# A change to a kernel

A Trainium2 kernel in raw Bass. Each change is traced through the code before it is run; then its result is given, and at the end why.

## The inputs

From the reference program:

~~~python
D_MODEL = 1024
BATCH = 1
SEQ = 512
DEPTH = 2
N_MEM = 256
NORM_EPS = 1e-6
A_HEAD_DIM = 64
A_WIDTH = D_MODEL // 2
A_HEADS = A_WIDTH // A_HEAD_DIM
A_DECAY_LORA = 64
A_ICLR_LORA = 64
A_GATE_LORA = 128
A_COLS = 3 * A_WIDTH + A_DECAY_LORA + A_ICLR_LORA + A_GATE_LORA
A_GN_EPS = 64e-5
B_HEAD_DIM = 64
B_WIDTH = D_MODEL // 2
B_HEADS = B_WIDTH // B_HEAD_DIM
B_COLS = 4 * B_WIDTH
RET_CHUNK = 128
ROPE_BASE = 10000.0
HYB_COLS = A_COLS + B_COLS
C_HEAD_DIM = 64
C_V_DIM = 2 * C_HEAD_DIM
C_HEADS = D_MODEL // C_V_DIM
Q_BLOCK = 128
REL_BUCKETS = 32
REL_MAX_DIST = 128
X_HEADS = 4
X_HEAD_DIM = D_MODEL // X_HEADS
D_FF = 4 * D_MODEL
N_EVEN = (DEPTH + 1) // 2
N_ODD = DEPTH // 2
MEM_LEN = 256
EPS = 1e-6
NEG_INF = -1e30
FORCE_SCORE = 1e4
POOL_WIDTH = D_MODEL // 2
POOL_WINDOWS = (2, 4, 8, 16)
POOL_GROUPS = len(POOL_WINDOWS)
POOL_GROUP_DIM = POOL_WIDTH // POOL_GROUPS
DN_WIDTH = D_MODEL - POOL_WIDTH
DN_HEAD_DIM = 128
DN_HEADS = DN_WIDTH // DN_HEAD_DIM
def setup_inputs(seed=0):
    out = dict(first_inputs(seed))
    for name, value in second_inputs(seed + 1).items():
        if name != "x":
            out[name + "_2"] = value
    return out
def setup_inputs(seed=0):
    import zlib
    import numpy as np
    out = dict(_drawn_inputs(seed))
    spreads = {}
    factors = {'mem_norm_w': 8.0,
     'norm_cross_w': 8.0,
     'rwkv_w2': 5.689,
     'rwkv_ln_w': 6.351,
     'rwkv_ln_b': 4.937,
     'ret_ln_w': 5.169,
     'diff_lq1': 5.17,
     'diff_lq2': 8.0,
     'diff_ln_w': 6.114,
     'a_o_norm_2': 3.269,
     'c_ln_2': 3.265,
     'c_pe_k_2': 8.0,
     'c_pe_v_2': 2.906,
     'xa_ln_2': 8.0,
     'xa_mem_ln_2': 6.455}
    for name, (base, spread) in spreads.items():
        noise = np.random.default_rng([zlib.crc32(name.encode()), seed]).standard_normal(out[name].shape)
        drawn = base * np.exp(spread * noise) if base else spread * noise
        out[name] = jnp.asarray(drawn.astype(out[name].dtype))
    for name, factor in factors.items():
        out[name] = (out[name] * factor).astype(out[name].dtype)
    return out
~~~

## The kernel

This version passes the check below. Parts that the changes do not touch are left out, as marked.

~~~python
from contextlib import ExitStack, contextmanager
from functools import partial
import math
import numpy as np
import concourse.bass as bass
from concourse import mybir
F32 = mybir.dt.float32
F32R = mybir.dt.float32r
ACT = mybir.ActivationFunctionType
ALU = mybir.AluOpType
AX = mybir.AxisListType
P = 128
# ... lines 13 to 15 left out
KD = D // P
NT = T // P
NM = M // P
FF = 4 * D
# ... lines 20 to 27 left out
NSA_HEADS, NSA_GROUPS, HD = 16, 4, 64
CMP_LEN, CMP_STRIDE = 32, 16
N_CMP = T // CMP_STRIDE - 1
# ... lines 31 to 37 left out
def mlp_blocks(w1, w2, layer):
    G = FF // 512
# ... lines 40 to 45 left out
def weight_plan():
    plan = {}
# ... lines 48 to 84 left out
    out, at = {}, 0
# ... lines 86 to 142 left out
class Signal:
    def __init__(self, sem):
        self.sem, self.total, self.base = sem, 0, 0
# ... lines 146 to 148 left out
    def at(self, n):
        return self.base + n
class Core:
    def __init__(self, nc, ctx, dram):
# ... lines 153 to 170 left out
        self.before = self.tri[:, 0, :]
# ... lines 172 to 185 left out
    def v(self, name, col=0):
        at = self.vec_at[name][0] + col
        return self.vec[:, at:at + 1]
    @contextmanager
    def memory(self, side="left"):
        with ExitStack() as ctx:
            def sb(name, shape, dt=F32):
                self.uses[name] = self.uses.get(name, 0) + 1
                name = name if self.uses[name] == 1 else f"{name}_{self.uses[name]}"
                return ctx.enter_context(self.nc.sbuf_tensor(name, shape, dt, side=side))
# ... lines 196 to 210 left out
    def close_chain(self):
        self.block = None
        self.chain.close()
    def link(self, eng, ins, done):
        ins.then_inc(done.sem, done.up())
        eng.wait_ge(done.sem, done.total)
    def load_block(self, sp, b, source=None, width=None, at=None):
# ... lines 218 to 244 left out
class Tables:
    def __init__(self, c, signal, *loads):
        self.c, self.loads = c, loads
        self.landed = c.begin(signal)
# ... lines 249 to 251 left out
    def wait(self, eng):
        eng.wait_ge(self.landed.sem, self.landed.at(16 * len(self.loads)))
def linear(c, name, x_hi, x_lo, n_tok, forms, act_evac=None, dve_evac=None, norm=None, side=None, tables=None, beside=None, start=None):
# ... lines 255 to 257 left out
        w = width // KD
        n = w // P if form == "T" else n_tok // P
        shapes.append((form, w, tile, n))
        tile += n
# ... lines 262 to 271 stand in the diff
        parts = [range(KD * i // n, KD * (i + 1) // n) for i in range(n)]
        pe_side = {n: side.sums, n + 1: side.spread_roots}
        act_side = {n: side.roots.root}
        dve_side = {n: side.roots.refine}
        for i, part in enumerate(parts):
            act_side[i], act_side[n + 1 + i] = partial(side.squares, part), partial(side.hi_parts, part)
            dve_side[i], dve_side[n + 1 + i] = partial(side.add_squares, part), partial(side.apply, part)
    late = norm and norm.late
    with c.stage("linear_tile_taken", "linear_tile_scaled") as (block, taken, scaled):
        if beside:
            beside.tiles_taken = taken
        if norm:
            norm.emit(block, None if blocks[0][0] else blocks[0])
        if side:
            @block.sync
            def _(sp):
                side.load(sp)
            @block.gpsimd
            def _(pool):
                side.lo_parts(pool)
        @block.sync
        def _(sp):
            if start:
                start.sp(sp)
            if tables:
                tables.issue(sp)
            for i, b in enumerate(blocks):
                c.load_ahead(sp, b[0] + 1 + RAW)
                if beside:
                    beside.sp(sp, i)
        @block.tensor
        def _(pe):
            for i, ((b, _, _), (form, w, t0, n)) in enumerate(zip(blocks, shapes)):
# ... lines 305 to 307 left out
                for j in range(n):
# ... lines 309 to 320 left out
                    if start and t < 4:
                        start.pe_bank(pe, t)
                    for n_m, (a, x) in enumerate(products):
                        if start and t == 0 and n_m % 3 == 0:
                            start.pe_input(pe, n_m // 3)
                        if norm and t == 0 and n_m % 3 == 0:
                            norm.parts.wait_hi(pe, n_m // 3)
                        elif norm and t == 0 and n_m % 3 == 2:
                            norm.parts.wait_lo(pe, n_m // 3)
                        mm = pe.matmul(out, a, x, start=n_m == 0, stop=n_m == len(products) - 1)
# ... lines 331 to 336 stand in the diff
                    beside.pe(pe, i)
        def scale(dve, t, j, form, w):
            dve.wait_ge(c.tile_done.sem, first_tile + t + 1)
            dve.wait_ge(norm.row_ready.sem, norm.row_ready.at(1))
# ... lines 341 to 345 left out
        def work(eng, split, evac, side_steps, late_steps, scale, beside_step, start_step=None):
            for i, (form, w, t0, n) in enumerate(shapes):
                following = blocks[i][0] + 1
                if following < len(c.blocks) and not (late and i == 1):
                    split(eng, following, c.blocks[following][2])
                if late and i == 0:
                    if start_step:
                        start_step(eng)
                    late_steps[0](eng)
                    split(eng, following + 1, c.blocks[following + 1][2])
                    late_steps[1](eng)
                if side and side.plan and i in side_steps:
                    side_steps[i](eng)
                scale_first = late and scale and evac and i == len(shapes) - 1
                for t in range(t0, t0 + n) if scale_first else ():
                    scale(eng, t, t - t0, form, w)
                for t in range(t0, t0 + n):
                    if late and scale and not scale_first:
                        scale(eng, t, t - t0, form, w)
                    if evac:
                        if late:
                            eng.wait_ge(scaled.sem, scaled.at(t + 1))
                        else:
                            eng.wait_ge(c.tile_done.sem, first_tile + t + 1)
                        evac(eng, t, c.ps[:, t % 4, :], taken)
                if i in side_steps and not side.plan:
                    side_steps[i](eng)
                if beside_step:
                    beside_step(eng, i)
# ... lines 375 to 382 left out
class InverseRoots:
    def __init__(self, c, sums, dim, eps, col):
        self.c, self.sums, self.dim, self.eps = c, sums, dim, eps
        self.var, self.std, self.r, self.half, self.rstd = (col[:, i, :] for i in range(5))
        self.summed, self.var_ready, self.root_ready, self.step, self.ready = \
            (c.begin(n) for n in ("sum_ready", "var_ready", "root_ready", "root_step", "rstd_ready"))
# ... lines 389 to 400 left out
class TokenRoots:
    def __init__(self, c, name, sums, dim, eps, col, turn=0):
        self.c, self.sums, self.dim, self.eps, self.turn = c, sums, dim, eps, turn
        self.var, self.std, self.r, self.half, self.rstd = col
        open_signal = c.counter if turn else c.begin
        self.var_ready, self.root_ready, self.step = (open_signal(f"{name}_{part}") for part in ("var_ready", "root_ready", "root_step"))
    def variance(self, dve):
        dve.tensor_scalar(self.var, self.sums, 1.0 / self.dim, self.eps, ALU.mult, ALU.add).then_inc(self.var_ready.sem, self.var_ready.up())
# ... lines 409 to 418 left out
class Parts:
    def __init__(self, c, src, weight, hi, lo, name="x"):
        self.c, self.src, self.weight, self.hi, self.lo = c, src, weight, hi, lo
        self.hi_ready, self.lo_ready = c.begin(f"{name}_hi_ready"), c.begin(f"{name}_lo_ready")
# ... lines 423 to 432 left out
        ins.then_inc(self.lo_ready.sem, self.lo_ready.up())
    def wait_hi(self, pe, k):
        pe.wait_ge(self.hi_ready.sem, self.hi_ready.at(k + 1))
# ... lines 436 to 442 stand in the diff
        super().__init__(c, c.hT, weight, sb("t_x_hi", [P, KD, T], F32R), sb("t_x_lo", [P, KD, T], F32R))
# ... lines 444 to 450 stand in the diff
            sb = self.scope.__enter__()
            self.room = sb("a_x_hi", [P, KD, T], F32R), sb("a_x_lo", [P, KD, T], F32R), sb("a_both", [P, KD])
        else:
            self.scope, self.room = place.scope, place.room
        hi, lo, self.both = self.room
        self.pair = pair
        super().__init__(c, c.hT, (lambda k: self.both[:, k:k + 1]) if pair else weight, hi, lo, "next_x" if place else "x")
        self.both_ready = c.begin("faded")
# ... lines 459 to 466 left out
class Squares:
    def __init__(self, c):
        self.c, self.scope = c, c.memory("right")
        self.room = self.scope.__enter__()("a_square", [P, 3, T])
        self.total = self.room[:, 0, :]
        self.made, self.added = c.begin("square_ready"), c.begin("square_added")
# ... lines 473 to 483 left out
class Added:
    def __init__(self, c, ahead):
        self.c, self.ahead = c, ahead
# ... lines 487 to 493 left out
    def sp(self, sp, i):
        pass
# ... lines 496 to 499 left out
    def act(self, act, i):
        added = self.tiles_taken
        for t in (2 * i, 2 * i + 1):
            if t < Ahead.EARLY:
                act.wait_ge(added.sem, added.at(t + 1))
                self.ahead.hi_part(act, t)
                self.ahead.squares.square(act, t)
class Norm:
    POOL, plan = 3, None
    def __init__(self, c, src, n_tok, weight, out_hi, out_lo, buf, col, source=None, row=None, ahead=None):
        self.late, self.row, self.ahead = row is not None, row, ahead
        self.c, self.src, self.weight, self.hi, self.lo, self.buf, self.source = c, src, weight, out_hi, out_lo, buf, source
        self.n_tok, self.col, self.tiles_taken = n_tok, col, None
# ... lines 513 to 534 left out
    def sums(self, pe, added=KD - 1):
# ... lines 536 to 539 left out
    def spread_roots(self, pe):
# ... lines 541 to 544 left out
    def lo_part(self, eng, k, done):
        eng.wait_ge(self.hi_ready.sem, self.hi_ready.at(k + 1))
        eng.tensor_tensor(self.lo[:, k, :], self.buf[:, k, 0:self.n_tok], self.hi[:, k, :].bitcast(F32), ALU.subtract).then_inc(done.sem, done.up())
# ... lines 548 to 574 left out
    def late_products(self, pe, t):
        if t == 1:
            pe.wait_ge(self.c.tables.sem, 48)
            self.sums(pe)
        elif t == 2:
            self.spread_roots(pe)
# ... lines 581 to 602 left out
            self.opening(dve)
    def emit_parts(self, block, first):
        c, done = self.c, self.ahead.EARLY if self.ahead else 0
        @block.scalar
# ... lines 607 to 612 stand in the diff
        def _(dve):
            for k in range(done, KD):
                self.parts.lo_part(dve, k)
    def emit_whole(self, block):
# ... lines 617 to 631 left out
        def _(pe):
            self.sums(pe)
            self.spread_roots(pe)
# ... lines 635 to 638 left out
class SquaredNorm(Norm):
    def __init__(self, c, ahead, col, row):
        super().__init__(c, c.hT, T, None, ahead.hi, ahead.lo, ahead.squares.room, col, row=row, ahead=ahead)
        self.tiles_taken = c.counter("linear_tile_taken")
# ... lines 643 to 648 left out
    def late_products(self, pe, t):
        if t == 0:
            self.sums(pe, 1)
        elif t == 1:
            self.spread_roots(pe)
class FinalNorm:
    def __init__(self, c, norm, weight, sum_taken, taken, out):
        self.c, self.norm, self.weight, self.taken, self.out = c, norm, weight, taken, out
        self.sum_taken = lambda k: sum_taken.at(taken + k + 1)
        self.residual = sum_taken
        self.squared, self.added, self.summed, self.spread, self.applied, self.stored = \
            (c.begin(n) for n in ("kk_ready", "kk_summed", "mean_ready", "spread", "normed", "out_stored"))
        col = norm.col
        self.roots = TokenRoots(c, "ret", c.ps[:, 0, 0:NT], D, EPS, [col[:, i, :] for i in range(5)])
    def place(self, k):
        return self.norm.buf[:, 1 + (k - 1) % 2 if k else 0, :]
    def square(self, act, k):
        act.wait_ge(self.residual.sem, self.sum_taken(k))
# ... lines 667 to 700 left out
class DoubleNorm(Norm):
    def __init__(self, c, n_tok, first_weight, ahead, buf, buf2, col, row, row1):
        super().__init__(c, c.hT, n_tok, None, ahead.hi, ahead.lo, buf, col, row=row, ahead=ahead)
        self.first_weight, self.buf2, self.row1 = first_weight, buf2, row1
        n = n_tok // P
        self.r12, self.ratio = col[:, 11, 0:n], col[:, 12, 0:n]
        self.cols = [[col[:, 5 * m + i, 0:n] for i in range(5)] for m in range(2)]
# ... lines 708 to 759 left out
class Split:
    late = False
    def __init__(self, c, src, hi, lo):
        self.c, self.src, self.hi, self.lo = c, src, hi, lo
# ... lines 764 to 773 left out
HT = T // 2
FIRST, SECOND = slice(0, HT), slice(HT, T)
class MixedTokens:
    def __init__(self, c, x_hi, x_lo, sb, scratch):
        self.c, self.x = c, scratch
        self.t_hi, self.t_lo = ([sb(f"mlp_t_{part}{i}", [P, 4, HT], F32R)[:, :, :] for i in range(3)] for part in ("hi", "lo"))
        self.scaled, self.made, self.hi_ready, self.lo_ready = (c.begin(n) for n in ("scaled", "tokens_mixed", "mixed_hi_ready", "mixed_lo_ready"))
        low, high = slice(0, 4), slice(4, 8)
        self.t1, self.t3, self.t2, self.t4 = (scratch[:, k, q] for k, q in ((low, FIRST), (low, SECOND), (high, SECOND), (high, FIRST)))
        self.kept = [self.t1, self.t3, self.t2, self.t4]
        self.parts = [*zip(self.t_hi, self.t_lo), (x_hi[:, low, SECOND], x_lo[:, low, SECOND])]
        plain = lambda k, q: (x_hi[:, k, q], x_lo[:, k, q])
        self.operands = {"b11": plain(low, FIRST), "b21": plain(high, FIRST), "b22": plain(high, SECOND),
                         "t1": self.parts[0], "t3": self.parts[1], "t2": self.parts[2], "t4": self.parts[3]}
    def scale(self, act, tiles, weight):
        for k in tiles:
# ... lines 790 to 802 left out
        self.mix(dve, self.t4, self.t4, self.t2)
    def hi_part(self, act, n):
        act.wait_ge(self.made.sem, self.made.at(n + 1))
        act.activation(self.parts[n][0], self.kept[n], ACT.Copy).then_inc(self.hi_ready.sem, self.hi_ready.up())
# ... lines 807 to 813 stand in the diff
    tile0 = c.tile_done.total
    ends = [2, 4]
    for g in range(G - 1):
        ends += [ends[-1] + n for n in (5, 7, 11, 15)]
# ... lines 818 to 821 left out
    with c.memory() as sb:
        x_hi, x_lo = c.ahead.hi, c.ahead.lo
        norm = SquaredNorm(c, c.ahead, sb("norm_col", [P, 5, NT]), sb("norm_row", [P, T])[:, :])
# ... lines 825 to 829 left out
        sums = [sb("mlp_sum", [P, 2, HT])[:, :, :], room[:, 4:6, FIRST], room[:, 6:8, FIRST]]
        stream = c.dram["weights"][off0:off0 + len(blocks) * P * BW].rearrange("(b p w) -> b p w", p=P, w=BW)
        with c.stage("relu_ready", "u_ready", "u_hi_ready", "u_lo_ready", "sum_taken", "step_hi_made", "step_lo_made", "weights_mixed",
                     "copied", "products_added") as \
                (block, relu_ready, u_ready, u_hi_ready, u_lo_ready, sum_taken, step_hi, step_lo, weights_mixed, copied, added):
            norm.emit(block)
            mixed = MixedTokens(c, x_hi, x_lo, sb, room)
            ahead = Ahead(c, *following, place=c.ahead) if following else None
            ending = FinalNorm(c, norm, *final[:1], sum_taken, 8 * (G - 1), *final[1:]) if final else None
# ... lines 839 to 850 left out
            def groups(eng, group, counts):
# ... lines 852 to 866 left out
            def weights_landed(eng, at, n):
                b = b0 + n(1)
                eng.wait_ge(c.landed[b % RAW].sem, at(lambda g: 16 * ((b0 + n(g)) // RAW + 1)))
            @block.scalar
            def _(act):
# ... lines 872 to 935 left out
                for n in range(2):
                    if n == 1 and b0 + 4 * G < len(c.blocks):
                        c.make_hi(act, b0 + 4 * G, c.blocks[b0 + 4 * G][2])
                    if ahead:
                        if n == 0:
                            ahead.wait_combined(act)
                        for k in ((0, 1, 2), (3, 4, 5, 6))[n]:
                            act.wait_ge(sum_taken.sem, sum_taken.at(8 * (G - 1) + k + 1))
# ... lines 944 to 949 left out
            def _(dve):
# ... lines 951 to 985 left out
                def sum_part(at, t, ends_at):
                    dve.wait_ge(c.tile_done.sem, at(lambda g: tile0 + ends_at(g) + t + 1))
                    dve.tensor_tensor(c.hT[:, t, :], c.hT[:, t, :], c.ps[:, 4 + t % 4, :], ALU.add).then_inc(sum_taken.sem, 1)
# ... lines 989 to 1073 left out
            def _(pe):
# ... lines 1075 to 1122 left out
                def back(g, at, n, before):
                    for j in range(2):
# ... lines 1125 to 1127 left out
                        for i in range(4):
                            if j:
                                pe.wait_ge(sum_taken.sem, at(lambda g: sum_taken.at(8 * g + i + 1)))
                            elif before:
                                pe.wait_ge(sum_taken.sem, at(lambda g: sum_taken.at(8 * g - 4 + i + 1)))
# ... lines 1133 to 1144 left out
                back(G - 1, lambda f: f(G - 1), lambda g: 4 * g + 2, True)
                if ending:
                    ending.finish_pe(pe, lambda pe: pe.wait_ge(added.sem, added.at(7 * (G - 1))))
            if ending:
# ... lines 1149 to 1158 stand in the diff
    def evac(act, t, psum, done):
        act.activation(dst[:, t, :], psum[:, 0:dst.shape[2]], ACT.Copy, scale=scale).then_inc(done.sem, done.up())
    return evac
class QuarterNorm(Norm):
    def __init__(self, c, weight, buf, col):
        super().__init__(c, c.hT, T, weight, None, None, buf, col)
        low, high = slice(0, 4), slice(4, 8)
        self.x11, self.x12, self.x21, self.x22 = (buf[:, k, q] for k, q in ((low, FIRST), (low, SECOND), (high, FIRST), (high, SECOND)))
# ... lines 1167 to 1183 left out
    def sp(self, sp, i):
        pass
    def pe(self, pe, i):
        pass
    def act(self, act, i):
        for t in (2 * i, 2 * i + 1):
            act.wait_ge(self.tiles_taken.sem, self.tiles_taken.at(t + 1))
            self.squares((t,), act)
    def dve(self, dve, i):
# ... lines 1193 to 1199 stand in the diff
               5: self.mix_others, 6: partial(self.lo_quarters, (3, 4)), 7: partial(self.lo_quarters, (5,))}
        return pe, act, dve
    def lo_parts(self, pool):
        pass
    def normalise(self, dve, tiles):
        dve.wait_ge(self.spread.sem, self.spread.at(1))
        for k in tiles:
# ... lines 1207 to 1240 left out
def linear_by_quarters(c, name, quarters, out, tiles_taken, kv_tiles):
# ... lines 1242 to 1250 left out
    first_product, sums = quarters.x12[:, 0:2, :], [quarters.x12[:, 2:4, :], quarters.x21[:, 0:2, :], quarters.x21[:, 2:4, :]]
    with c.stage("step_hi_made", "step_lo_made", "weights_mixed", "copied", "products_added") as (block, step_hi, step_lo, weights_mixed, copied, added):
# ... lines 1253 to 1261 left out
        def landed(eng, b):
            eng.wait_ge(c.landed[b % RAW].sem, 16 * (b // RAW + 1))
# ... lines 1264 to 1271 left out
        def _(act):
# ... lines 1273 to 1285 left out
            for n in range(units):
# ... lines 1287 to 1296 left out
                following = tops[n] + 2
# ... lines 1298 to 1300 left out
        def _(dve):
# ... lines 1302 to 1329 left out
            for n in range(units):
# ... lines 1331 to 1351 left out
                following = tops[n] + 2
# ... lines 1353 to 1385 left out
def output_and_cross(c, sb, out_name, y, cross):
# ... lines 1387 to 1417 left out
    c.ahead = Ahead(c, mlp_weight)
    c.ahead.squares = Squares(c)
    added = Added(c, c.ahead)
    linear(c, name + "_o", x_hi, x_lo, T, ["T"] * 4, dve_evac=added.evac, beside=added, start=o_ready)
class MemoryReady:
    def __init__(self, c, norm):
        self.norm, self.taken = norm, c.counter("linear_tile_taken")
        self.tiles = self.taken.total
        self.hi, self.lo_pool, self.lo_dve = norm.hi_ready.total, norm.lo_pool.total, norm.lo_dve.total
    def parts(self, eng):
        eng.wait_ge(self.norm.hi_ready.sem, self.hi)
        eng.wait_ge(self.norm.lo_pool.sem, self.lo_pool)
        eng.wait_ge(self.norm.lo_dve.sem, self.lo_dve)
    def pe_bank(self, pe, t):
        pe.wait_ge(self.taken.sem, self.tiles - 3 + t)
    def sp(self, sp):
        pass
    def pe_input(self, pe, k):
        if k == 0:
            self.parts(pe)
    def act(self, act):
        self.parts(act)
        act.wait_ge(self.taken.sem, self.tiles)
class HeadsReady:
    def __init__(self, exp_ready, turned_taken, o_lo_ready, last):
        self.exp_ready, self.turned_taken, self.o_lo_ready, self.last = exp_ready, turned_taken, o_lo_ready, last
    def pe_bank(self, pe, t):
        if t < 2:
            pe.wait_ge(self.exp_ready.sem, self.exp_ready.at(self.last + t))
        else:
            pe.wait_ge(self.turned_taken.sem, self.turned_taken.at(self.last + t - 2))
    def sp(self, sp):
        pass
    def pe_input(self, pe, k):
# ... lines 1452 to 1457 stand in the diff
    def wait(self, eng):
        eng.wait_ge(self.gated.sem, self.gated.at(4))
    def sp(self, sp):
        self.wait(sp)
    def act(self, act):
        self.wait(act)
    def pe_bank(self, pe, t):
        pass
    def pe_input(self, pe, k):
        pass
# ... lines 1468 to 1477 left out
        S = lambda n: c.ps[:, n % 2, :].rearrange("p (i m) -> p i m", m=M)
# ... lines 1479 to 1576 left out
def head_norm(c, y, n, heads, dim, eps, buf, center=False, gain=None, gate=None, out=None, early=None):
# ... lines 1578 to 1580 left out
    with c.memory() as sb, c.stage("mean_ready", "centered", "square_ready", "rstd_spread", "norm_ready", "gated") as \
# ... lines 1582 to 1629 left out
        def _(dve):
            roots.refine(dve)
            for j in range(n):
# ... lines 1633 to 1635 left out
                if gain:
                    ins = dve.scalar_tensor_tensor(y[:, j, :], y[:, j, :], gain(j), c.ps[:, 4 + j % 4, :], ALU.mult, ALU.mult)
# ... lines 1638 to 1643 left out
def diff_mixer(c, cross):
    H, lam_init = 8, 0.8 - 0.6 * math.exp(-0.3)
    with c.memory() as sb:
        o = sb("d_o", [P, H, T])
        gain = sb("d_gain", [P, 1])
        with c.memory() as sb2:
            qT, kT = sb2("d_qT", [P, H, T]), sb2("d_kT", [P, H, T])
            v = sb2("d_v", [P, NT, D])
            bias = sb2("d_bias", [P, H, T])
            neg_lam = sb2("d_neg_lam", [P, 1])
# ... lines 1654 to 1659 left out
                    b, i = divmod(t - 16, NT)
                    ins = act.activation(v[:, i, 256 * b:256 * b + 256], psum[:, 0:256], ACT.Copy)
                ins.then_inc(done.sem, done.up())
            with c.memory() as sb3:
# ... lines 1664 to 1670 stand in the diff
class DiffTables:
    FLIPS = 7
    def __init__(self, c, sb, bias, neg_lam, gain, H, lam_init):
        self.c, self.bias, self.neg_lam, self.gain, self.H, self.lam_init = c, bias, neg_lam, gain, H, lam_init
        self.bucket, self.table, self.rows, self.flip = sb("d_bucket", [33, T + P]), sb("d_table", [33, H]), sb("d_rows", [H, T + P]), sb("d_flip", [P, P])
        self.lam4 = sb("d_lam4", [P, 4, HD])
        self.lam_dot, self.lam_exp = sb("d_lam_dot", [P, 2]), sb("d_lam_exp", [P, 2])
        self.row_set, self.table_landed, self.rows_ready, self.rows_copied, self.rows_stored, self.bias_landed, self.flipped, self.taken_act, \
            self.taken_dve, self.lam_prod, self.lam_dot_ready, self.lam_exp_ready, self.lam_ready = \
            (c.begin(n) for n in ("mask_row_set", "table_landed", "rows_ready", "rows_copied", "rows_stored", "bias_landed", "bias_flipped",
                                  "bias_taken_act", "bias_taken_dve", "lam_prod_ready", "lam_dot_ready", "lam_exp_ready", "lam_ready"))
    def sp(self, sp, i):
# ... lines 1683 to 1689 left out
        elif i == 4:
# ... lines 1691 to 1694 left out
            sp.dma_start(self.bias[:, :, :], mirrored).then_inc(self.bias_landed.sem, self.bias_landed.up(16))
    def pe(self, pe, i):
# ... lines 1697 to 1702 left out
        elif i >= self.FLIPS and 2 * (i - self.FLIPS) < self.H:
# ... lines 1704 to 1710 left out
            for n in range(2):
                pe.matmul(c.ps[:, 6 + n, :], self.flip[:, :], self.bias[:, h + n, :], start=True, stop=True).then_inc(self.flipped.sem, self.flipped.up())
    def act(self, act, i):
        c = self.c
        if i == 2:
            for n in range(2):
                act.wait_ge(self.rows_ready.sem, self.rows_ready.at(n + 1))
                act.activation(self.rows[:, 320 * n:320 * n + 320], c.ps[0:self.H, 6 + n, 0:320], ACT.Copy).then_inc(self.rows_copied.sem, self.rows_copied.up())
        elif i == 4:
            act.wait_ge(self.lam_dot_ready.sem, self.lam_dot_ready.at(1))
            act.activation(self.lam_exp[:, :], self.lam_dot[:, :], ACT.Exp).then_inc(self.lam_exp_ready.sem, self.lam_exp_ready.up())
        elif i >= self.FLIPS and 2 * (i - self.FLIPS) < self.H:
            h = 2 * (i - self.FLIPS)
            act.wait_ge(self.flipped.sem, self.flipped.at(h + 1))
            act.activation(self.bias[:, h, :], c.ps[:, 6, :], ACT.Copy).then_inc(self.taken_act.sem, self.taken_act.up())
    def dve(self, dve, i):
        c = self.c
        if i == 0:
            dve.memset(self.table[32:33, :], MASKED).then_inc(self.row_set.sem, self.row_set.up())
            dve.tensor_scalar(self.gain[:, :], c.v("diff_ln_w"), 1.0 - self.lam_init, None, ALU.mult).then_inc(self.lam_ready.sem, self.lam_ready.up())
# ... lines 1731 to 1738 left out
        elif i >= self.FLIPS and 2 * (i - self.FLIPS) < self.H:
            h = 2 * (i - self.FLIPS) + 1
            dve.wait_ge(self.flipped.sem, self.flipped.at(h + 1))
            dve.tensor_copy(self.bias[:, h, :], c.ps[:, 7, :]).then_inc(self.taken_dve.sem, self.taken_dve.up())
def diff_core(c, sb, qT, kT, v, y, bias, neg_lam, gain, H):
# ... lines 1744 to 1751 left out
    sums, col = sb("d_sums", [P, NT * H]), sb("d_col", [P, 5, NT * H])
    by_head = lambda ap: ap.rearrange("p (h e) -> p h e", e=P)
    BATCHES = (slice(0, 3 * H), slice(3 * H, 4 * H))
    with c.stage("scores_ready", "logits_ready", "exp_ready", "inv_ready", "ratio_ready", "attn_ready", "turned",
# ... lines 1756 to 1814 left out
        def _(act):
# ... lines 1816 to 1838 left out
            def take_back(m):
                dst, src = back(m)
                act.wait_ge(turned_back.sem, turned_back.at(m + 1))
                act.activation(dst, src, ACT.Copy, scale=gain[:, :]).then_inc(back_act.sem, back_act.up())
# ... lines 1843 to 1860 left out
        def _(dve):
# ... lines 1862 to 1886 left out
            def take_back(m):
                dst, src = back(m)
                dve.wait_ge(turned_back.sem, turned_back.at(m + 1))
                dve.tensor_scalar(dst, src, gain[:, :], None, ALU.mult).then_inc(back_dve.sem, back_dve.up())
# ... lines 1891 to 2016 left out
class RwkvKeys:
    def __init__(self, c, sb, sh, a, kk, lw, cum, e, f, lora, rest, chunk_decay, mixed, tables):
        self.c, self.sh, self.k, self.gd, self.a, self.kk, self.lw, self.cum, self.e, self.f = c, sh, sh[:, 4:8, :], sh[:, 13, :], a, kk, lw, cum, e, f
        self.lora, self.rest, self.chunk_decay, self.mixed, self.tables = lora, rest, chunk_decay, mixed, tables
        self.pick, self.spreads = sb("r_head_pick", [P, 4, 8]), sb("r_head_spread", [8, 4, P])
        self.head_tables = Tables(c, "head_tables_landed", (self.pick[:, :, :], "head_pick"), (self.spreads[:, :, :], "head_spread"))
        self.var, self.std, self.root0, self.half = (e[0:8, n, :] for n in range(4))
        self.inv = self.std
        self.tanh, self.lora_done, self.sigmoid, self.squared, self.summed, self.var_ready, self.root, self.step, self.inv_ready, self.spread, \
            self.factor, self.exp_ready = \
            (c.begin(n) for n in ("tanh_ready", "lora_done", "sigmoid_ready", "kk_ready", "kk_summed", "kk_var_ready", "kk_root_ready", "step",
                                  "inv_ready", "spread", "gained", "exp_ready"))
    def sp(self, sp, i):
        if i == 0:
            self.head_tables.issue(sp)
    def pe(self, pe, i):
        c = self.c
        if i in (1, 2):
            if i == 1:
                self.tables.wait(pe)
                pe.wait_ge(c.tables.sem, 48)
# ... lines 2038 to 2046 left out
        elif i == 3:
            self.head_tables.wait(pe)
# ... lines 2049 to 2057 left out
    def act(self, act, i):
# ... lines 2059 to 2064 left out
        elif i in (1, 2):
            for n, j in enumerate((2 * i - 2, 2 * i - 1)):
                act.wait_ge(self.lora_done.sem, self.lora_done.at(2 * j + 2))
                act.activation(self.lw[:, j, :], c.ps[:, 4 + 2 * n, :], ACT.Sigmoid, bias=c.v("rwkv_w0", j)).then_inc(sigmoid.sem, sigmoid.up())
                act.activation(self.a[:, j, :], c.ps[:, 5 + 2 * n, :], ACT.Sigmoid, bias=c.v("rwkv_a0", j)).then_inc(sigmoid.sem, sigmoid.up())
# ... lines 2070 to 2087 left out
    def dve(self, dve, i):
        c, step, exp_ready = self.c, self.step, self.exp_ready
        if i == 2:
            dve.wait_ge(c.tables.sem, 48)
# ... lines 2092 to 2115 left out
def rwkv_mixer(c, y):
    y_a = y[:, 0:4, :]
    with c.memory() as sb:
        sh = sb("r_sh", [P, 14, T])
        lora, g2 = sb("r_lora", [P, HALF]), sb("r_g2", [P, HALF])
        tables = Tables(c, "lora_landed", (lora[:, :], "rwkv_lora"), (g2[:, :], "rwkv_g2"))
# ... lines 2122 to 2127 left out
        with c.memory() as sb2:
            x_hi, x_lo = sb2("r_x_hi", [P, KD, T], F32R), sb2("r_x_lo", [P, KD, T], F32R)
            PAD = 2
# ... lines 2131 to 2245 left out
def rwkv_chunks(c, sb, r, k, a, kk, tok_a, tok_b, tok_k, tok_v, chunk_decay, work, spare, free):
    H = 8
# ... lines 2248 to 2393 left out
class Rotary:
    def __init__(self, c, tables, q, k, rotary, swap, xi, zeta, other, kz, qx):
        self.c, self.tables, self.q, self.k, self.rotary, self.swap, self.xi, self.zeta = c, tables, q, k, rotary, swap, xi, zeta
        self.other, self.kz, self.qx = other, kz, qx
        self.swapped, self.part, self.rotated, self.turned, self.kz_ready = (c.begin(n) for n in ("swapped", "sin_part", "rotated", "turned", "kz_ready"))
    def sp(self, sp, i):
        pass
    def act(self, act, i):
        pass
    def pe(self, pe, i):
        c, taken = self.c, self.c.signals["linear_tile_taken"]
        if i == 2:
            self.tables.wait(pe)
# ... lines 2407 to 2426 left out
    def dve(self, dve, i):
        if i == 2:
            self.tables.wait(dve)
# ... lines 2430 to 2438 left out
def retention_mixer(c, y_b, early, gate_done):
    H = 8
    with c.memory() as sb:
# ... lines 2442 to 2444 left out
        tables = Tables(c, "ret_tables_landed", (rotary[:, :, :], "rotary"), (swap[:, :], "swap"), (dmat[:, :, :], "ret_dmat"),
# ... lines 2446 to 2470 left out
        sums, col = sb("t_sums", [P, NT, H]), sb("t_col", [P, NT, 5, H])
# ... lines 2472 to 2474 left out
        with c.stage("scores_done", "weighted", "update_done", "faded", "state_ready", "state_set", "o_done", "square_ready", "sum_ready", "normed", "turned", "gated") as \
# ... lines 2476 to 2535 left out
            def _(dve):
# ... lines 2537 to 2557 left out
                def sum_squares(p):
                    dve.wait_ge(square_ready.sem, square_ready.at(p + 1))
                    dve.tensor_reduce(sums[:, p, :], by_head(square[:, p % 2, :]), AX.X, ALU.add).then_inc(summed.sem, summed.up())
# ... lines 2561 to 2584 left out
class Pooling:
    PAD = 16
    def __init__(self, c, y_pool, u, s1, s2, inv, edge, w, norm):
        self.c, self.x, self.u, self.s1, self.s2, self.inv, self.edge, self.w, self.norm = c, y_pool, u, s1, s2, inv, edge, w, norm
        self.tables = Tables(c, "nsa_tables_landed", (inv[:, :, :], "pool_inv"), (w[:, :, :], "pool_w"))
        self.step, self.x_ready, self.done, self.scaled = (c.begin(n) for n in ("step", "x_ready", "y_done", "scaled"))
    def sp(self, sp, i):
        if i == 1:
            self.tables.issue(sp)
    def pe(self, pe, i):
        if i == 5:
            self.tables.wait(pe)
# ... lines 2597 to 2599 left out
    def act(self, act, i):
        if i == 6:
            for g in range(4):
                act.wait_ge(self.done.sem, self.done.at(g + 1))
                act.activation(self.x[:, g, :], self.c.ps[:, 4 + g, :], ACT.Copy, scale=self.c.v("a_pool_scale_2", g)).then_inc(self.scaled.sem, self.scaled.up())
    def dve(self, dve, i):
# ... lines 2606 to 2616 left out
        if i == 4:
            self.tables.wait(dve)
# ... lines 2619 to 2626 left out
def pool_delta_mixer(c, y):
    H, W = 4, 4
    y_dn = y[:, 4:8, :]
    with c.memory() as sb:
# ... lines 2631 to 2634 left out
        with c.memory() as sb2:
            x_hi, x_lo = c.ahead.hi, c.ahead.lo
            RING, PAD = 3, Pooling.PAD
            pad = sb2("g_pad", [P, RING, W - 1 + T])
            u, sums = sb2("p_u", [P, 4, PAD + T]), sb2("p_sums", [P, 2 * 4 * (PAD + T)])
# ... lines 2640 to 2676 left out
            linear(c, "pool_delta", x_hi, x_lo, T, ["T"] * 11, act_evac=evac, dve_evac=convolve, norm=norm,
                   beside=Pooling(c, y[:, 0:4, :], u, s1, s2, inv, edge, pool_w, norm))
# ... lines 2679 to 2707 left out
def delta_prepare(c, sb, ab, q, k, v, d, d_beta, tok_w, tok_v, tok_k, chunk_decay, carry, q_root):
    H, N = 4, T // CH
# ... lines 2710 to 2722 left out
    with c.stage("tables_landed", "act_step", "step", "square_ready", "sum_ready", "spread", "norm_ready", "turned", "turned_taken", "cols_done", "copied",
# ... lines 2724 to 2781 left out
        def _(act):
# ... lines 2783 to 2789 left out
            act.activation(soft[:, :], soft[:, :], ACT.Ln, bias=1.0).then_inc(act_step.sem, act_step.up())
# ... lines 2791 to 2840 left out
def delta_chunks(c, sb, work, q, tT, attnT, u0, wT, tok_w, tok_v, tok_k, chunk_decay, carry, q_root, o_buf, gate, y):
    H = 4
# ... lines 2843 to 2872 left out
    square, sums, col = sb("g_square", [P, 2, 2, P]), sb("g_sums", [P, 2 * T // CH]), sb("g_o_col", [P, 5, 2 * T // CH])
# ... lines 2874 to 2884 left out
        at = lambda hh: slice(P * hh, P * hh + P)
# ... lines 2886 to 2994 left out
def nsa_mixer(c, cross):
    with c.memory() as sb:
        q = sb("n_q", [P, 8, T])
        with c.memory() as sb2:
            kvc = sb2("n_kvc", [P, NSA_GROUPS + 1, T])
            ks, kw = sb2("n_ks", [P, NSA_GROUPS, T]), sb2("n_kw", [P, NSA_GROUPS, T])
            vs, vw = sb2("n_vs", [P, NT, 256]), sb2("n_vw", [P, NT, 256])
            gates, gates_by_token = sb2("n_gates", [P, NT, 48]), sb2("n_gates_by_token", [48, T])
            ckT, cv = sb2("n_ckT", [P, NSA_GROUPS * N_CMP]), sb2("n_cv", [P, 256])
            half = (slice(0, 64), slice(64, 128))
            w1, w2, any_key, dist = sb2("n_w1", [P, CMP_LEN, P]), sb2("n_w2", [P, 2, HD]), sb2("n_any", [P, NT]), sb2("n_dist", [P, T])
            inv_slope = sb2("n_inv_slope", [P, NSA_HEADS // 2])
            tables = Tables(c, "nsa_tables_landed", (w1[:, :, :], "cmp_w1"), (w2[:, :, :], "cmp_w2"), (any_key[:, :], "cmp_any"),
                            (dist[:, :], "neg_dist"), (inv_slope[:, :], "nsa_inv_slope"), (kvc[:, NSA_GROUPS, 0:CMP_LEN], "cmp_pe"))
            with c.stage("rows_cleared") as (block, cleared):
                @block.vector
                def _(dve):
                    dve.memset(kvc[:, NSA_GROUPS, :], 0.0).then_inc(cleared.sem, cleared.up())
            def evac(act, t, psum, done):
                if t < 4:
                    kind, pair = divmod(t, 2)
                    for s in range(2):
                        ins = act.activation(kvc[half[kind], 2 * pair + s, :], psum[half[s], :], ACT.Copy)
                elif t < 12:
                    ins = act.activation(q[:, t - 4, :], psum, ACT.Copy, scale=HD ** -0.5)
                elif t == 12:
                    ins = act.activation(gates_by_token[:, :], psum[0:48, :], ACT.Sigmoid)
# ... lines 3022 to 3029 left out
                ins.then_inc(done.sem, done.up())
            cprobT = w1[:, :, :].rearrange("p (j l) d -> p j (l d)", j=NSA_HEADS // 2)
            with c.memory() as sb3:
# ... lines 3033 to 3039 stand in the diff
            nsa_core(c, sb2, q, ks, kw, vs, vw, gates, cprobT, cv, slots, dist, inv_slope)
        output_and_cross(c, sb, "c_out", q, cross)
class Compressed:
    def __init__(self, c, sb, tables, w1, w2, any_key, kvc, q, gates, gates_by_token, ckT, cv, cprobT):
        self.c, self.tables, self.w1, self.w2, self.any_key, self.kvc, self.q = c, tables, w1, w2, any_key, kvc, q
        self.gates, self.gates_by_token, self.ckT, self.cv, self.cprobT = gates, gates_by_token, ckT, cv, cprobT
# ... lines 3046 to 3057 left out
    def sp(self, sp, i):
        if i == 0:
            self.bias_table.issue(sp)
    def pe(self, pe, i):
        c, n, taken = self.c, self.n, self.tiles_taken
        if i == 2:
            self.tables.wait(pe)
            pe.wait_ge(taken.sem, taken.at(4))
            for l in range(CMP_LEN):
                for b in range(2):
                    rows = slice(64 * b, 64 * b + 64)
                    mm = pe.matmul(c.ps[:, 4 + b, 0:n + N_CMP].rearrange("p (g c) -> p g c", c=N_CMP), self.w1[rows, l, :],
                                   self.kvc[rows, :, l:l + CMP_STRIDE * (N_CMP - 1) + 1:CMP_STRIDE], start=l == 0, stop=l == CMP_LEN - 1)
                    if l == CMP_LEN - 1:
                        mm.then_inc(self.hidden_done.sem, self.hidden_done.up())
        elif i == 3:
            pe.wait_ge(self.hidden_ready.sem, self.hidden_ready.at(2))
            for s in range(2):
                pe.matmul(c.ps[64 * s:64 * s + 64, 6, 0:n], self.w2[:, 0, :], self.hidden[:, 0, :], start=True, stop=True)
# ... lines 3077 to 3098 left out
        elif i in (8, 9):
# ... lines 3100 to 3116 left out
    def act(self, act, i):
# ... lines 3118 to 3124 left out
        elif i == 3:
            act.wait_ge(self.cmp_done.sem, self.cmp_done.at(1))
            act.activation(self.ckT[:, :], c.ps[:, 6, 0:n], ACT.Copy).then_inc(self.cmp_taken.sem, self.cmp_taken.up())
            for s in range(2):
                rows = slice(64 * s, 64 * s + N_CMP)
                act.activation(self.cv[rows, :], c.ps[rows, 7, 0:256], ACT.Copy).then_inc(self.cmp_taken.sem, self.cmp_taken.up())
# ... lines 3131 to 3135 left out
        elif i in (8, 9):
# ... lines 3137 to 3140 left out
    def dve(self, dve, i):
# ... lines 3142 to 3145 left out
        elif i == 6:
            self.bias_table.wait(dve)
# ... lines 3148 to 3173 left out
        elif i in (8, 9):
# ... lines 3175 to 3178 left out
def nsa_core(c, sb, q, ks, kw, vs, vw, gates, cprobT, cv, slots, dist, inv_slope):
# ... lines 3180 to 3185 left out
    at = lambda s, m: slice(2 * m + s, 2 * m + s + 1)
    with c.stage("q_scaled", "scores_ready", "logits_ready", "exp_ready", "inv_ready", "probs_ready", "turned",
# ... lines 3188 to 3249 left out
        def take_turned(eng, n, parity, taken):
            for y, (s, m) in enumerate(pieces):
                if y % 2 == parity:
                    piece, w = 4 * n + y, P * (units[n][1] + 1)
                    eng.wait_ge(turned.sem, turned.at(piece + 1))
                    if n >= 2:
                        eng.wait_ge(o_ready.sem, o_ready.at(n - 1))
# ... lines 3257 to 3317 left out
def program(nc, dram, stop=99):
    with ExitStack() as ctx:
        c = Core(nc, ctx, dram)
        c.source, c.tables = c.begin("source_landed"), c.begin("tables_landed")
        landed = c.tables
# ... lines 3323 to 3332 left out
        def cross(l, mem_name, mem_weight, mem_at, weight, at, mlp_weight):
            return l, mem_name, lambda k: c.v(mem_weight, mem_at + k), lambda k: c.v(weight, at + k), lambda k: c.v(mlp_weight, at + k)
        def vectors(name):
            at, n = c.vec_at[name]
# ... lines 3337 to 3347 stand in the diff
        for step in steps[stop] if isinstance(stop, slice) else steps[:stop]:
            step()
def pack_weights(inputs):
    parts = []
# ... lines 3352 to 3367 left out
def pack_inputs(inputs):
    tiles = lambda a: np.ascontiguousarray(a[0].T.reshape(KD, P, -1).transpose(1, 0, 2))
# ... lines 3370 to 3372 left out
    arrays["x"] = tiles(inputs["x"])
    arrays["mem"] = tiles(inputs["mem"])
    arrays["mem_2"] = tiles(inputs["mem_2"])
# ... lines 3376 to 3382 left out
    w1 = [inputs[n][0].reshape(CMP_LEN, HD, P).transpose(1, 0, 2) for n in ("c_w1_k_2", "c_w1_v_2")]
    arrays["cmp_w1"] = np.concatenate(w1)
# ... lines 3385 to 3387 left out
def build(nc, shapes, stop=99):
    dram = {}
    for name, shape in shapes.items():
        dram[name] = nc.dram_tensor(f"in_{name}", shape, F32, kind="ExternalInput").ap()
    dram["bias_rows"] = nc.dram_tensor("bias_rows", (8, T + P), F32, kind="Internal").ap()
    dram["out"] = nc.dram_tensor("out_h", (P, KD, T), F32, kind="ExternalOutput").ap()
# ... lines 3394 to 3403 left out
~~~

## The check

Each version is built for the chip and then run in the instruction-level simulator with its race detector on. The run must end, and the outputs must be finite and agree with the reference within bounds. A version can fail by a data race, a semaphore race, a deadlock, NaN or inf, wrong values, a read of memory that it has not written, or a refusal by the build. The simulator fills memory that was never written with NaN and refuses most reads of bytes that still belong to an earlier tile.

## Change 1, to the kernel above

~~~diff
--- before.py
+++ after.py
@@ -262,10 +262,10 @@
     first_tile = c.tile_done.total
     for _, _, t0, n in shapes:
         c.tiles_end.append(first_tile + t0 + n)
-    pe_side, act_side, dve_side = {}, {}, {}
+    pe_side, pe_tiles, act_side, dve_side = {}, {}, {}, {}
     if side and side.plan:
         side.start()
-        pe_side, act_side, dve_side = side.plan()
+        pe_tiles, act_side, dve_side = side.plan()
     elif side:
         side.start()
         n = (len(blocks) - 2) // 2
@@ -331,6 +331,8 @@
                     mm.then_inc(c.tile_done.sem, c.tile_done.up())
                     if late:
                         norm.late_products(pe, t)
+                    if t in pe_tiles:
+                        pe_tiles[t](pe)
                 if i in pe_side:
                     pe_side[i](pe)
                 if beside:
@@ -436,7 +438,7 @@
     def wait_lo(self, pe, k):
         pe.wait_ge(self.lo_ready.sem, self.lo_ready.at(k + 1))
 class EarlyParts(Parts):
-    EARLY = KD
+    EARLY, source_done = KD, None
     def __init__(self, c, weight):
         self.scope = c.memory("right")
         sb = self.scope.__enter__()
@@ -444,7 +446,7 @@
     def close(self):
         self.scope.__exit__(None, None, None)
 class Ahead(Parts):
-    EARLY = KD - 1
+    EARLY, source_done = KD - 1, None
     def __init__(self, c, weight, pair=None, place=None):
         if place is None:
             self.scope = c.memory("right")
@@ -607,6 +609,8 @@
         def _(act):
             if self.tiles_taken:
                 act.wait_ge(self.tiles_taken.sem, self.tiles_taken.at(KD))
+            elif self.ahead and self.ahead.source_done:
+                self.ahead.source_done.act(act)
             for k in range(done, KD):
                 self.parts.hi_part(act, k)
         @block.vector
@@ -807,7 +811,7 @@
     def lo_part(self, dve, n):
         dve.wait_ge(self.hi_ready.sem, self.hi_ready.at(n + 1))
         dve.tensor_tensor(self.parts[n][1], self.kept[n], self.parts[n][0].bitcast(F32), ALU.subtract).then_inc(self.lo_ready.sem, self.lo_ready.up())
-def mlp(c, name, following=None, final=None):
+def mlp(c, name, following=None, final=None, chained=False):
     G = FF // 512
     blocks = c.where[name]
     b0, off0, _ = blocks[0]
@@ -1149,10 +1153,13 @@
                 @block.sync
                 def _(sp):
                     ending.finish_sp(sp)
-    c.close_chain()
+    if not chained:
+        c.close_chain()
     c.ahead.squares.close()
     if following:
         c.ahead = ahead
+        if chained:
+            c.ahead.source_done = PerceptronDone(sum_taken, 8 * G)
     else:
         c.ahead.close()
 def tile_evac(dst, scale=1.0):
@@ -1193,7 +1200,7 @@
         if i:
             self.add_squares((2 * i - 2, 2 * i - 1), dve)
     def plan(self):
-        pe = {0: self.sums, 1: self.spread_roots}
+        pe = {2: self.sums, 4: self.spread_roots}
         act = {1: self.roots.root, 3: partial(self.hi_quarters, (0,)), 4: partial(self.hi_quarters, (1, 2)), 6: partial(self.hi_quarters, (3, 4)),
                7: partial(self.hi_quarters, (5,))}
         dve = {0: partial(self.add_squares, (6, 7)), 1: self.roots.refine, 2: self.first_tiles, 3: self.second_tiles, 4: self.mix_first,
@@ -1452,6 +1459,20 @@
         pe.wait_ge(self.o_lo_ready.sem, self.o_lo_ready.at(2 * (k // 2) + 2))
     def act(self, act):
         pass
+class PerceptronDone:
+    def __init__(self, sum_taken, tiles):
+        self.sum_taken, self.tiles = sum_taken, sum_taken.at(tiles)
+    def wait(self, eng):
+        eng.wait_ge(self.sum_taken.sem, self.tiles)
+    def sp(self, sp):
+        self.wait(sp)
+    def act(self, act):
+        self.wait(act)
+    def pe_bank(self, pe, t):
+        if t == 1:
+            self.wait(pe)
+    def pe_input(self, pe, k):
+        pass
 class GateDone:
     def __init__(self, gated):
         self.gated = gated
@@ -1664,7 +1685,8 @@
                 x_hi, x_lo = c.ahead.hi, c.ahead.lo
                 linear(c, "diff", x_hi, x_lo, T, ["T"] * 8 + ["N"] * 4, act_evac=evac,
                        norm=Norm(c, c.hT, T, None, x_hi, x_lo, o, sb3("norm_col", [P, 5, NT]), row=sb3("norm_row", [P, T])[:, :], ahead=c.ahead),
-                       beside=DiffTables(c, sb3, bias, neg_lam, gain, H, lam_init))
+                       beside=DiffTables(c, sb3, bias, neg_lam, gain, H, lam_init), start=c.ahead.source_done)
+            c.close_chain()
             c.ahead.close()
             diff_core(c, sb2, qT, kT, v, o, bias, neg_lam, gain, H)
         output_and_cross(c, sb, "diff_out", o, cross)
@@ -3033,7 +3055,8 @@
                 x_hi, x_lo = c.ahead.hi, c.ahead.lo
                 linear(c, "nsa", x_hi, x_lo, T, ["T"] * 8 + ["N"] + ["T"] + ["N"], act_evac=evac, tables=tables,
                        norm=Norm(c, c.hT, T, None, x_hi, x_lo, q, sb3("norm_col", [P, 5, NT]), row=sb3("norm_row", [P, T])[:, :], ahead=c.ahead),
-                       beside=Compressed(c, sb3, tables, w1, w2, any_key, kvc, q, gates, gates_by_token, ckT, cv, cprobT))
+                       beside=Compressed(c, sb3, tables, w1, w2, any_key, kvc, q, gates, gates_by_token, ckT, cv, cprobT), start=c.ahead.source_done)
+            c.close_chain()
             c.ahead.close()
             extra = sb2("n_slots", [P, 15, T])
             slots = [kvc[:, n, :] for n in range(5)] + [extra[:, n, :] for n in range(15)]
@@ -3337,11 +3360,11 @@
             return c.vec[:, at:at + n]
         steps = [
             lambda: hybrid(c, rwkv_retention_mixer, "hyb_out", cross(0, "mem", "mem_norm_w", 0, "norm_cross_w", 0, "norm_mlp_w")),
-            lambda: mlp(c, "mlp0", (lambda k: c.v("norm_mix_w", KD + k),)),
+            lambda: mlp(c, "mlp0", (lambda k: c.v("norm_mix_w", KD + k),), chained=True),
             lambda: diff_mixer(c, cross(1, "mem", "mem_norm_w", 0, "norm_cross_w", KD, "norm_mlp_w")),
             lambda: mlp(c, "mlp1", (None, (vectors("final_norm_w"), vectors("a_ln_2")))),
             lambda: hybrid(c, pool_delta_mixer, "a_out", cross(2, "mem_2", "xa_mem_ln_2", 0, "xa_ln_2", 0, "ff_ln_2")),
-            lambda: mlp(c, "mlp2", (lambda k: c.v("c_ln_2", k),)),
+            lambda: mlp(c, "mlp2", (lambda k: c.v("c_ln_2", k),), chained=True),
             lambda: nsa_mixer(c, cross(3, "mem_2", "xa_mem_ln_2", KD, "xa_ln_2", KD, "ff_ln_2")),
             lambda: mlp(c, "mlp3", final=(lambda k: c.v("final_ln_2", k), dram["out"])),
         ]
~~~

### Trace

1. The hunks in order.
- `linear`: a new dict `pe_tiles`; a planned side's PE steps move from block index `i` to tile index `t`.
- The PE loop calls `pe_tiles[t](pe)` after each tile.
- `EarlyParts` and `Ahead` get `source_done = None`.
- `emit_parts`: ScalarE may call `source_done.act` before the last high part.
- `mlp` takes `chained`; when set, it skips `c.close_chain()` and stores `PerceptronDone(sum_taken, 8 * G)`.
- `QuarterNorm.plan`: `sums` at tile 2, `spread_roots` at tile 4.
- The new class `PerceptronDone` waits on `sum_taken`.
- `diff_mixer` and `nsa_mixer` pass `start=c.ahead.source_done` and close the chain after their `linear`.
- `program`: `mlp0` and `mlp2` become chained.

2. Can the moved PE steps deadlock? Two tiles per block are taken, so block 0 holds tiles 0 and 1, block 1 holds 2 and 3, block 2 holds 4 and 5. Old places: `sums` after tile 1, `spread_roots` after tile 3. New places: after tiles 2 and 4. ScalarE's `roots.root` and VectorE's `roots.refine` stand at `i = 1`, and `first_tiles` at `i = 2`. Tile 2 needs the split of block 1, which `work` issues at `i = 0`. Tile 4 needs the split of block 2, issued at the head of `i = 1` before the side step, and bank 0 empty, which is tile 0's evacuation at `i = 0`. VectorE at `i = 2` first splits block 3, which needs at most block 1's tiles, and then waits for the spread after tile 4. No step waits on a later one of its own queue, so the cycle is not there. Without a plan, `pe_tiles` stays empty and `pe_side` works as before.

3. Is the count 8G right? FF = 4096, so G = 8 and the count is 64. `sum_part` adds 1 per tile of hT, eight tiles per group. `FinalNorm` uses `sum_taken.at(taken + k + 1)` with `taken = 8 * (G - 1)` = 56, so k = 7 gives 64. The figures agree. `self.tiles` is computed at once from the current base, so a later `begin` does not shift it.

4. Is bank 0 safe for tile 0, where `pe_bank` does nothing at t = 0? The residual adds read `c.ps[:, 4 + t % 4, :]`, banks 4 to 7. The earlier product banks are read before the last group's u is made, and `back(G - 1, ...)` on PE needs that u. PE's own order then covers tile 0, as far as the printed lines go. From t = 1 the wait for 64 stands before the matmul. `late_products` at t == 1 calls `sums` after it, so writes into other banks also follow the last residual add.

5. Does the last high part read a finished hT tile? `EARLY` is 7, so `for k in range(done, KD)` runs k = 7 only, after `source_done.act` has waited for 64. PE's `wait_hi(pe, 7)` follows that high part. This is ordered.

6. May diff's new tensors overlay mlp's freed left memory? The last VectorE add waits for the last `tile_done`, behind which lie PE's last reads of mlp data and the ScalarE work that fed them. VectorE's own `memset(self.table[32:33, :])` comes after. SP waits in `start.sp(sp)` before `beside.sp`. ScalarE's first high part waits 64. What `emit` gives GpSimd for a late norm is left out and is not guessed.

7. What else now joins the open block? Before `linear`, `nsa_mixer` holds a stage of its own: `with c.stage("rows_cleared") as (block, cleared):`, with `dve.memset(kvc[:, NSA_GROUPS, :], 0.0).then_inc(cleared.sem, cleared.up())`. Its bytes are kvc slot 4, all T = 512 columns, 128 partitions.

The tables of the following `linear` contain `(kvc[:, NSA_GROUPS, 0:CMP_LEN], "cmp_pe")`. That is a DMA write into columns 0 to 31 of the same slot. So the memset must land before this DMA.

8. What ordered the two before? Nothing printed waits on `cleared`; the name is used only in the increment. In the old code mlp2 ended with `c.close_chain()`, so the stage stood outside any open chain, and the boundary between its block and `linear`'s block was the only order available. Since that version passes, the boundary must have supplied it.

9. What orders them now? `mlp2` is chained, so `c.block` is still set when the stage is entered. The stage body is left out, but the new `close_chain` after `linear` and the semaphore-based `PerceptronDone` make sense only if these stages join the open block. Then the queues are:
- VectorE: ..., the 64th `sum_part` with its increment of `sum_taken`, then the memset, then `linear`'s work.
- SP: `start.sp(sp)`, which is a wait on `sum_taken.sem` for `sum_taken.at(64)`; then `tables.issue(sp)`, whose sixth load writes kvc[:, 4, 0:32].

SP is released by the 64th increment, and the memset comes after that increment on VectorE. The wait therefore says nothing about the memset. The Trainium skill's big-picture page states that engines run in parallel and synchronise only through semaphores, and its DMA page gives the completion semaphore as the kernel author's ordering. The DMA's landing increments the tables' semaphore, which VectorE does not wait on before the memset.

10. Can another wait close it? `Tables.issue` has two unseen lines, but `Tables` is constructed without `cleared`. `PerceptronDone.sp` waits only on `sum_taken`. In `linear`, SP's first acts are `start.sp` and `tables.issue`; `load_ahead` comes later. PE waits with `self.tables.wait(pe)` and for four taken tiles, which protects the read from the DMA but does not order memset against DMA. If the memset lands last, the `cmp_pe` values are zeroed; the finding is two unordered writes in either case.

11. The same question for the diff part: row 32 of `d_table` is set to `MASKED` by VectorE, and the semaphore `mask_row_set` is kept for it. The table's DMA lines are left out. That memset stood in the same stage before the change too, so the chain takes no barrier from between them.

12. Weighing. The tile-index move, the count of 64, bank 0 and hT close. The fault met is the VectorE memset of kvc slot 4 against the SP DMA of `cmp_pe` into its first 32 columns, left without order once the chain spans mlp2 and nsa. It holds on every schedule as a missing order, so the race detector should report it before any value is compared. The remaining doubt is the unseen stage body, should it fence inside a chain. The forecast is a data race.

Verdict before the run: it fails with a data race (chance of passing: 12 in 100).

### Result

The version failed with a data race.

~~~text
RaceCondition: Single-core race (core 0)
WRITE(n_kvc) without proper synchronization with prior op WRITE(n_kvc) which is DVE instruction #2340, but this WRITE is only synchronized with DVE instructions through #2339. The current op is SDMA packets on HWDGE queue of SP (qSPDynamicHW) engines 0,1,2,3,4,5,6,7,8,9,10,11,12,13,14,15 (#231 on engine 0).
Prior Instruction I-22568 : DVE Memset out=[dt.float32@n_kvc_set+2048:[[2560, 128], [1, 512]]] mode=Const constant=0  update:S[rows_cleared]++1
Current Instruction I-22585 :  SP DMACopy out=[dt.float32@n_kvc_set+2048:[[2560, 128], [1, 32]]] in=[dt.float32@in_cmp_pe_set:[[32, 128], [1, 32]]] queue=qSPDynamicHW mode=Copy oob_is_err=True cce_op=AluOpType.bypass single_packet=False ant_dge_precooked=True  update:S[nsa_tables_landed]+=16
  Fi
~~~

## Trying a fix

Step 9 found this fault: prior write DVE #2340 is the `kvc` memset of 512 columns; the SP DMA I-22585 writes 32 of them, ordered only through DVE #2339. Chaining `mlp2` removed the boundary. SP must wait for `rows_cleared` before `tables.issue`; the clearing stage can hold that wait.

~~~diff
--- before.py
+++ after.py
@@ -3033,4 +3033,7 @@
                 def _(dve):
                     dve.memset(kvc[:, NSA_GROUPS, :], 0.0).then_inc(cleared.sem, cleared.up())
+                @block.sync
+                def _(sp):
+                    sp.wait_ge(cleared.sem, cleared.at(1))
             def evac(act, t, psum, done):
                 if t < 4:
~~~

SP's own order puts the wait before `tables.issue`, so the `cmp_pe` write follows the memset. PE's `self.tables.wait(pe)` then covers the other columns of slot 4 too. VectorE needs nothing from SP that stands behind this wait, so no cycle is seen. The count is one memset, one increment. What remains is a second unordered pair in the new nsa chain that this race hid, in left-out lines; a pass is likely. Chance of passing: 85 in 100.

The patched version passed the check.

The run confirms the cause and the patch; it was run in the simulator and not on a chip. SP's wait stands in its queue ahead of `tables.issue(sp)`, so the patch cures the fault, and the run showed no second one. It gives up no part of the change: only SP waits, though every table load is held behind the memset when only `cmp_pe` needs it. The try's sentence that VectorE needs nothing from SP behind the wait holds only up to the memset: `self.bias_table.wait(dve)` needs a load that SP issues behind it, but the memset stands earlier in VectorE's queue, so there is still no cycle. The wait could also stand in `linear`, before `tables.issue(sp)`, if `cleared` were passed to it.

## Why change 1 failed

The Trainium skill's big-picture page gives the rule: engines run in parallel and are ordered only by semaphores, so a count reached before a later write says nothing of that write. Before the change, the `c.close_chain()` at the end of `mlp2` likely gave the clearing stage a block of its own, whose end ordered the two writes. A chip would be exposed too: a late memset could zero the `cmp_pe` values (not run).

The trace in hindsight. The forecast before the run was right. Steps 7 to 10 decided it: same bytes, no wait on `cleared`, and a `sum_taken` count reached before the memset. Step 9 inferred the unseen stage body; the message settles that doubt. Steps 2, 4, 6, 8 and 11 also lean on left-out lines.

To carry over. When consecutive stages are merged into one open chain, look for what the removed boundary ordered, above all a stage whose semaphore nobody waits on. For any two accesses to the same bytes of which one is a write, compute or DMA, two matmuls or transposes on PE aside (unless they write from different row tiles of one tiling mode), check that a wait or an explicit drain still orders the later one after the earlier one has completed: a wait on the earlier one's own increment, or on an increment that is itself ordered after it.
